# A change to a kernel

A Trainium2 kernel in Tile for eight cores. Each change is traced through the code before it is run; then its result is given, and at the end why.

## The inputs

From the reference program:

~~~python
D_MODEL = 1024
BATCH = 1
SEQ = 256
DEPTH = 2
GRID_W = 64
CTX_LEN = 256
M_HEADS = 4
M_DQK = 128
M_DV = 256
M_CHUNK = 64
M_QK = M_HEADS * M_DQK
M_V = M_HEADS * M_DV
M_GATES = 2 * 2 * M_HEADS
A_HEADS = 8
A_KV_HEADS = 2
A_GROUP = A_HEADS // A_KV_HEADS
A_HD = 128
A_Q = A_HEADS * A_HD
A_KV = A_KV_HEADS * A_HD
Q_BLOCK = 128
ROPE_THETA = 10000.0
C_WIDTH = D_MODEL
CONV_K = 3
D_FF = 4 * D_MODEL
N_MOD = 6
EPS = 1e-6
COL_SIZES = (M_QK, M_QK, M_V, M_V, M_GATES, A_Q, A_KV, A_KV, C_WIDTH, C_WIDTH, C_WIDTH, D_MODEL, D_MODEL, D_MODEL)
IN_COLS = sum(COL_SIZES)
kernel_name = 'hybrid_mlstm_gqa_shortconv_prefix_block'
_drawn_inputs = setup_float32
def setup_float32(seed: int = 0) -> dict:
    key = jax.random.key(0)
    ks = jax.random.split(key, 24)
    nrm = jax.random.normal
    f32 = jnp.float32
    ib = 0.1 * nrm(ks[8], (DEPTH, 2, 1, M_HEADS), f32)
    fb = 3.0 + jnp.linspace(0.0, 3.0, M_HEADS, dtype=f32)[None, None, None, :] + 0.1 * nrm(ks[9], (DEPTH, 2, 1, M_HEADS), f32)
    return {
        'x': nrm(ks[0], (BATCH, SEQ, D_MODEL), f32),
        'c': nrm(ks[1], (BATCH, D_MODEL), f32),
        'ctx': nrm(ks[2], (BATCH, CTX_LEN, D_MODEL), f32),
        'c_ctx': nrm(ks[3], (D_MODEL,), f32),
        'w_ada': nrm(ks[4], (DEPTH, D_MODEL, N_MOD * D_MODEL), f32) * (0.5 * D_MODEL ** -0.5),
        'b_ada': 0.02 * nrm(ks[5], (DEPTH, N_MOD * D_MODEL), f32),
        'norm1': 1.0 + 0.05 * nrm(ks[6], (DEPTH, D_MODEL), f32),
        'norm2': 1.0 + 0.05 * nrm(ks[7], (DEPTH, D_MODEL), f32),
        'w_in': nrm(ks[10], (DEPTH, D_MODEL, IN_COLS), f32) * D_MODEL ** -0.5,
        'mlstm_gate_b': jnp.concatenate([ib, fb], axis=2),
        'mlstm_norm': 1.0 + 0.05 * nrm(ks[11], (DEPTH, M_V), f32),
        'q_norm': 1.0 + 0.05 * nrm(ks[12], (DEPTH, A_HD), f32),
        'k_norm': 1.0 + 0.05 * nrm(ks[13], (DEPTH, A_HD), f32),
        'conv_w': nrm(ks[14], (DEPTH, CONV_K, C_WIDTH), f32) * CONV_K ** -0.5,
        'w_proj_m': nrm(ks[15], (DEPTH, M_V, D_MODEL), f32) * M_V ** -0.5,
        'w_proj_a': nrm(ks[16], (DEPTH, A_Q, D_MODEL), f32) * A_Q ** -0.5,
        'w_proj_c': nrm(ks[17], (DEPTH, C_WIDTH, D_MODEL), f32) * C_WIDTH ** -0.5,
        'w_out': nrm(ks[18], (DEPTH, D_MODEL, D_MODEL), f32) * D_MODEL ** -0.5,
        'w_up': nrm(ks[19], (DEPTH, D_MODEL, D_FF), f32) * D_MODEL ** -0.5,
        'w_down': nrm(ks[20], (DEPTH, D_FF, D_MODEL), f32) * D_FF ** -0.5,
        'final_norm': 1.0 + 0.05 * nrm(ks[21], (D_MODEL,), f32),
    }
def setup_float32(seed=0):
    import zlib
    import numpy as np
    out = dict(_drawn_inputs(seed))
    spreads = {}
    factors = {'mlstm_norm': 8.0, 'q_norm': 8.0, 'k_norm': 8.0}
    for name, (base, spread) in spreads.items():
        noise = np.random.default_rng([zlib.crc32(name.encode()), seed]).standard_normal(out[name].shape)
        drawn = base * np.exp(spread * noise) if base else spread * noise
        out[name] = __import__('jax').numpy.asarray(drawn.astype(out[name].dtype))
    for name, factor in factors.items():
        out[name] = (out[name] * factor).astype(out[name].dtype)
    return out
def setup_inputs():
    return {k: jnp.asarray(v).astype(jnp.bfloat16) for k, v in setup_float32(0).items()}
~~~

## The kernel

This version passes the check below. Parts that the changes do not touch are left out, as marked.

~~~python
import numpy as np
import concourse.bass as bass
from concourse import mybir
BF = mybir.dt.bfloat16
F32 = mybir.dt.float32
AF = mybir.ActivationFunctionType
OP = mybir.AluOpType
AX = mybir.AxisListType
EPS = 1e-6
COL = dict(mq=0, mk=512, mv=1024, mo=2048, mg=3072, aq=3088, ak=4112, av=4368,
           u=4624, gb=5648, gc=6672, ga=7696, gB=8720, gC=9744)
GROUPS = [list(range(8))]
NEG = -1.0e30
def input_shard_spec():
    return {}
def _tables():
    pos = np.arange(256)
    inv = 10000.0 ** (-np.arange(32, dtype=np.float32) / 32.0)
    ang = np.stack([pos // 64, pos % 64], -1).astype(np.float32)[:, :, None] * inv.astype(np.float32)
    cs, sn = np.cos(ang), np.sin(ang)
    cosf = np.stack([cs, cs], 2).reshape(256, 128)
    sinf = np.stack([-sn, sn], 2).reshape(256, 128)
    rope = np.stack([cosf, sinf], 1).reshape(2, 128, 2, 128).transpose(1, 0, 2, 3)
# ... lines 24 to 35 left out
def kernel(tc, ins, outs):
    K(tc, ins, outs).run()
class K:
    def __init__(self, tc, ins, outs):
        self.tc, self.ins, self.outs, self.nc = tc, ins, outs, tc.nc
        self.last_mm = {}
    def mm(self, out, lhsT, rhs, start, stop, key):
        tc, nc = self.tc, self.nc
        i = nc.tensor.matmul(out, lhsT, rhs, start=start, stop=stop)
        self._chain(i, key)
        return i
    def tr(self, out, in_, ident, key):
        i = self.nc.tensor.transpose(out, in_, ident)
        self._chain(i, key)
        return i
    def _chain(self, i, key):
        k = id(key)
        if k in self.last_mm and not getattr(self, "ordered", False):
            self.tc.add_manual_dep(i.ins, self.last_mm[k][0].ins.name, mybir.DependencyInfo(
                mybir.DependencyClass.NoSync, mybir.DependencyReason.DATA), reason="bank order")
        self.last_mm[k] = (i, key)
    def psum(self, dt=F32):
        self.np_ = getattr(self, "np_", 0) + 1
        n = 512 if dt == F32 else 1024
        return self.pp.tile([128, n], dt, name=f"ps{self.np_}", tag="ps")
    def warm(self, n):
        p = self.psum()
        for _ in range(n):
            self.mm(p[:], self.ones[:], self.ones[:].unsqueeze(1).to_broadcast([128, 4, 128]), True, True, p)
    def sb(self, shape, dt, name, tag=None, bufs=None):
        kw = {}
        if bufs:
            kw["bufs"] = bufs
        return self.pool.tile(shape, dt, name=name, tag=tag or name, **kw)
    def keep(self, shape, dt, name):
        d = self.__dict__.setdefault("kept", {})
        if name not in d:
            d[name] = self.sb(shape, dt, name)
        return d[name]
    def rsqrt(self, ms, name):
        y = self.sb(list(ms.shape), F32, name + "y", tag="nwy", bufs=2)
        self.nc.gpsimd.tensor_scalar(y[:], ms, EPS, None, op0=OP.add)
        self.nc.gpsimd.tensor_tensor(y[:], y[:], self.mhalf[:].to_broadcast(list(ms.shape)), op=OP.pow)
        return y
    def rsqrt_act(self, src, shape, scale, name):
        x = self.sb(shape, F32, name + "l", tag="lnx", bufs=2)
        y = self.sb(shape, F32, name + "e", tag="lny", bufs=2)
        self.nc.scalar.activation(x[:], src, AF.Sqrt, bias=self.eps[:, 0:1], scale=scale)
        self.nc.vector.reciprocal(y[:], x[:])
        return y
    def act_table(self, f, dep=None):
        d = self.sb([128, 1], F32, "tdum", bufs=2)
        self.nc.scalar.activation(d[:], self.eps[:] if dep is None else dep, f, scale=0.0, bias=self.eps[:, 0:1])
    def run(self):
        tc, nc, ins = self.tc, self.nc, self.ins
        self.pid = pid = nc.partition_id()
        self.head = pid // 2
        self.half = pid % 2
        with tc.tile_pool(name="sb", bufs=1) as self.pool, \
                tc.tile_pool(name="w", bufs=1) as self.wp, \
                tc.tile_pool(name="ps", bufs=8, space=bass.MemoryType.PSUM) as self.pp:
            self.body()
    def after(self, inst, dep):
        self.tc.add_manual_dep(inst.ins, dep.ins.name, mybir.DependencyInfo(
            mybir.DependencyClass.Sync, mybir.DependencyReason.DATA), reason="DMA queue order")
    def ld(self, out, in_, gate=None):
        i = self.nc.sync.dma_start(out=out, in_=in_)
        if gate is not None:
            self.after(i, gate)
        return i
    def load_win(self, l, names, gate=None):
        nc, ins, wp, pid = self.nc, self.ins, self.wp, self.pid
        w = ins["w_in"]
        W = self.W
        def src(c0, off, n):
            return w[l, :, bass.ds(off + c0, n)].rearrange("(k p) c -> p k c", p=128)
        for nm in names:
            n = dict(mg=16, mv=256, mo=256, at=384).get(nm, 128)
            W[nm] = wp.tile([128, 8, n], BF, name=f"w{nm}{l}", tag="w" + nm)
            if nm == "mg":
                self.ld(W[nm][:], w[l, :, 3072:3088].rearrange("(k p) c -> p k c", p=128), gate)
            elif nm == "at":
                kv = (pid // 4) * 128
                for j, (sn, off) in enumerate((("aq", pid * 128), ("ak", kv), ("av", kv))):
                    self.ld(W["at"][:, :, j * 128:(j + 1) * 128], src(COL[sn], off, 128), gate)
            elif nm[0] == "m":
                self.ld(W[nm][:], src(COL[nm], self.head * n, n), gate)
            else:
                self.ld(W[nm][:], src(COL[nm], pid * 128, 128), gate)
    def load_post(self, l, names, gate=None):
        nc, ins, wp, pid = self.nc, self.ins, self.wp, self.pid
        W = self.W
        for nm in names:
            if nm[0] == "p":
                W[nm] = wp.tile([128, 8, 128], BF, name=f"w{nm}{l}", tag="w" + nm)
                src = ins["w_proj_" + nm[1]][l, :, bass.ds(pid * 128, 128)].rearrange("(k p) c -> p k c", p=128)
            elif nm == "out":
                W[nm] = wp.tile([128, 8, 1024], BF, name=f"wout{l}", tag="wout")
                for h in range(2):
                    self.ld(W[nm][:, 4 * h:4 * h + 4, :], ins["w_out"][l, h * 512:(h + 1) * 512, :].rearrange("(k p) c -> p k c", p=128), gate[h] if type(gate) is tuple else gate)
                continue
            elif nm == "up":
                W[nm] = wp.tile([128, 8, 512], BF, name=f"wup{l}", tag="wup")
                src = ins["w_up"][l, :, bass.ds(pid * 512, 512)].rearrange("(k p) c -> p k c", p=128)
            else:
                W[nm] = wp.tile([128, 4, 1024], BF, name=f"wdown{l}", tag="wdown")
                src = ins["w_down"][l, bass.ds(pid * 512, 512), :].rearrange("(j p) c -> p j c", p=128)
            self.ld(W[nm][:], src, gate)
    def load_ada(self, l, c0, n, parts, gate=None):
        o = 0
        for t in parts:
            m = t.shape[2]
            self.ld(t, self.ins["w_ada"][l, :, bass.ds(self.pid * n + (c0 + o), m)].rearrange("(k p) c -> p k c", p=128), gate)
            o += m
    def mods(self, parts, bias, dst):
        n = sum(t.shape[2] for t in parts) // 128
        pm = self.psum()
        i = 0
        for t in parts:
            for u in range(t.shape[2] // 128):
                for k in range(8):
                    self.mm(pm[:, i * 2:i * 2 + 2], t[:, k, u * 128:(u + 1) * 128], self.sc[:, k, :], k == 0, k == 7, pm)
                i += 1
        m = self.sb([128, n, 2], F32, f"mods{n}")
        self.last = self.nc.vector.tensor_tensor(m[:], pm[:, 0:2 * n].rearrange("p (a b) -> p a b", b=2), bias.unsqueeze(2).to_broadcast([128, n, 2]), op=OP.add)
        self.bcast(dst, m[:], "R p a b -> S p R a b")
        return m
    def body(self):
# ... lines 164 to 167 left out
        self.W = {}
        ENG = mybir.EngineType
# ... lines 170 to 172 left out
        adaA = self.wp.tile([128, 8, 256], BF, name="adaA", tag="wmo")
# ... lines 174 to 187 left out
        self.rope = sb([128, 2, 2, 128], F32, "rope")
# ... lines 189 to 193 left out
        with tc.manual_schedule(engines={ENG.PE, ENG.Activation, ENG.DVE, ENG.SP, ENG.Pool}):
# ... lines 195 to 208 left out
            with tc.collective(replica_groups=GROUPS, shared_outs=[self.modA[:]], sems=1) as cc:
# ... lines 210 to 246 left out
                D = sb([128, 2, 4, 128], BF, "D", tag="GS")
# ... lines 248 to 288 left out
        G = sb([128, 8, 2], F32, "G00")
# ... lines 290 to 297 left out
        self.gb = sb([128, 2], F32, "gb")
# ... lines 299 to 317 left out
        with tc.manual_schedule(engines={ENG.PE, ENG.Pool}):
# ... lines 319 to 321 left out
            adaB = self.wp.tile([128, 8, 512], BF, name="adaB", tag="wup")
            self.load_ada(0, 2048, 512, [adaB[:]])
            with tc.collective(replica_groups=GROUPS, shared_outs=[B0[nm][:] for nm in ("yc", "ya", "ym")] + [self.modB0[:]], sems=4) as cc:
                self.cc, self.sem_i = cc, 0
                W1 = {}
                def swap(f):
                    W0, self.W = self.W, W1
                    f()
                    self.W = W0
                def late():
                    late_setup()
                    self.load_post(0, ("out",), self.last_tm)
                def modb0():
                    self.mods([adaB[:]], self.cols[:, 18:22], self.modB0)
                    self.make_G(0, 1)
                    self.load_post(0, ("up", "down"))
                self.load_post(0, ("pc", "pa", "pm"))
                for _ in self.mixers(0, B0, {"late": late, "mod": modb0}):
                    pass
        with tc.manual_schedule(engines={ENG.PE, ENG.Pool, ENG.DVE, ENG.Activation}):
            B0.update(C0 := self.ybufs(0))
            B1 = {"xn1_%d" % s: sb([128, 8, 256], BF, f"xn1_{s}_1", tag=f"X{s}") for s in range(2)}
            with tc.collective(replica_groups=GROUPS, shared_outs=[t[:] for t in C0.values()] + [t[:] for t in B1.values()] + [self.modB1[:]], sems=11) as cc:
                self.cc, self.sem_i = cc, 0
                self.act_table(AF.Sqrt, self.th[:, 2, 0:1])
                shift_rows, s1, s2, stat2, up, down, fin = self.post(0, B0)
                xn = [None, None]
                swap(lambda: self.load_win(1, ("at", "u"), self.last_th))
                s1()
                shift_rows(0)
                s2(0)
                s2(1)
                stat2(0)
                shift_rows(1)
                stat2(1)
                self.gains(1)
                self.warm(2)
                ada1 = [self.wp.tile([128, 8, c], BF, name=f"ada1{t}", tag=t) for t, c in (("wmo", 256), ("wgC", 128), ("wgB", 128), ("wga", 128), ("wmq", 128))]
                parts = [t[:] for t in ada1]
                self.load_ada(1, 0, 768, parts, self.last_r2)
                swap(lambda: self.load_win(1, ("gc", "gb", "mk", "mg")))
                up(0)
                up(1, (0,))
                down(0)
                self.mods(parts, self.cols[:, 22:28], self.modB1)
                self.make_G(1, 0)
                self.make_G(1, 1)
                swap(lambda: self.load_win(1, ("mq", "mv", "mo")))
                up(1, (1,))
                xn[0] = fin(0)
                def n0():
                    self.norm_ag(0, xn[0], 1, 0, 32, B1["xn1_0"])
                down(1, {1: n0})
                self.warm(3)
                swap(lambda: self.load_win(1, ("gC", "gB", "ga"), self.last_xn))
                xn0 = self.last_xn
                def ctx():
                    xn[1] = fin(1)
                def ctx2():
                    self.norm_ag(1, xn[1], 1, 0, 32, B1["xn1_1"])
                    swap(lambda: self.load_post(1, ("out",), (xn0, self.last_xn)))
                self.W = W1
                self.xres = xn
                l1 = self.mixers(1, B1, {"ctx": ctx, "ctx2": ctx2})
                next(l1)
            for nm in ("yc", "ya", "ym"):
                B1[nm] = sb([128, 8, 256], BF, f"{nm}1", tag=nm)
            with tc.collective(replica_groups=GROUPS, shared_outs=[B1[nm][:] for nm in ("yc", "ya", "ym")], sems=3) as cc:
                self.cc, self.sem_i = cc, 0
                next(l1, None)
            B1.update(C1 := self.ybufs(1))
            with tc.collective(replica_groups=GROUPS, shared_outs=[t[:] for t in C1.values()], sems=8) as cc:
                self.cc, self.sem_i = cc, 0
                self.act_table(AF.Sqrt, self.th[:, 2, 0:1])
                shift_rows, s1, s2, stat2, up, down, fin = self.post(1, B1)
                xf = [None, None]
                s1()
                shift_rows(0)
                s2(0)
                s2(1)
                stat2(0)
                shift_rows(1)
                stat2(1)
                self.warm(2)
                up(0), up(1, (0,)), down(0), up(1, (1,)), down(1)
                for s in range(2):
                    xf[s] = fin(s)
            fin = [sb([128, 8, 128], BF, f"fin{s}", tag=("yc", "ya")[s]) for s in range(2)]
            rr = [sb([128, 8, 16], F32, f"rr{s}") for s in range(2)]
            with tc.collective(replica_groups=GROUPS, shared_outs=[f[:] for f in fin + rr], sems=4) as cc:
                self.cc, self.sem_i = cc, 0
# ... lines 413 to 431 left out
    def ybufs(self, l):
        sb = self.sb
        T = 256 if l == 0 else 128
        B = {}
# ... lines 436 to 441 left out
    def bcast(self, dst, src, pat, kind="repeat"):
        return self.bcast_ap(dst[:], dst, src, pat, kind)
    def bcast_ap(self, dst_ap, dst, src, pat, kind="repeat"):
        cc = self.cc
        s = cc.sems[self.sem_i]
        self.sem_i += 1
        inc = cc.remote_dma_broadcast_einops(dst_ap, src, remote_sem=s, **{kind: pat})
        cc.wait_inc(s, inc, acquire=[dst_ap])
# ... lines 450 to 457 left out
    def make_G(self, l, which):
        j = 0 if which == 0 else 3
        g0 = (28 if which == 0 else 44) + l * 8
        G = self.sb([128, 8, 2], F32, f"G{l}{which}")
        gc = self.cols[:, g0:g0 + 8].unsqueeze(2).to_broadcast([128, 8, 2])
        if l == 0:
            self.nc.vector.scalar_tensor_tensor(G[:], self.modcol(l, j + 1), 1.0, gc, op0=OP.add, op1=OP.mult)
        else:
            self.nc.gpsimd.tensor_scalar(G[:], self.modcol(l, j + 1), 1.0, None, op0=OP.add)
            self.nc.gpsimd.tensor_tensor(G[:], G[:], gc, op=OP.mult)
        self.G[l, which] = G
# ... lines 469 to 475 left out
    def stat(self, x, t):
        return self.rsqrt_act(self.sumsq(x, t)[:, 0:t], [128, t], 1.0 / 1024, "st")
    def norm_ag(self, s, x, l, which, t, dst, ms=None):
        nc, sb = self.nc, self.sb
        ms = s if ms is None else ms
        bc = lambda ap: ap[:, :, ms:ms + 1].to_broadcast([128, 8, t])
        xg = sb([128, 8, 32], F32, "nxg", tag="mg0", bufs=2)
        nc.gpsimd.tensor_tensor(xg[:, :, 0:t], x[:], bc(self.G[l, which][:]), op=OP.mult)
        r = self.stat(x, t)
        nc.vector.tensor_tensor(xg[:, :, 0:t], xg[:, :, 0:t], r[:].unsqueeze(1).to_broadcast([128, 8, t]), op=OP.mult)
        xb = sb([128, 8, t], BF, "nxb", tag=f"nxb{t}", bufs=2)
        self.last_xn = nc.vector.tensor_tensor(xb[:], xg[:, :, 0:t], bc(self.modcol(l, 0 if which == 0 else 3)), op=OP.add)
        self.bcast_ap(dst[:].rearrange("p k (r t) -> p k r t", r=8), dst, xb[:], "R p k t -> S p k R t")
    def gains(self, l):
        sb, g = self.sb, self.nc.gpsimd
        self.GC = GC = sb([128, 2, 2, 128], F32, "GC")
        self.GS = GS = sb([128, 2, 2, 128], F32, "GS")
        qg = self.qkg[:, l, :, :]
        for i in range(2):
            g.tensor_tensor(GC[:, i], self.rope[:, i, 0, :].unsqueeze(1).to_broadcast([128, 2, 128]), qg, op=OP.mult)
        qgv = qg.rearrange("p j (a h f) -> p (j a) h f", a=2, h=2)
        for i in range(2):
            for h in range(2):
                sv = self.rope[:, i, 1, :].rearrange("p (a h f) -> p a h f", a=2, h=2)[:, :, h, :]
                for j in range(2):
                    g.tensor_tensor(GS[:, i, j].rearrange("p (a h f) -> p a h f", a=2, h=2)[:, :, h, :], sv, qgv[:, 2 * j:2 * j + 2, 1 - h, :], op=OP.mult)
    def mixers(self, l, B, hooks):
        nc, tc, sb, psum, W, mm = self.nc, self.tc, self.sb, self.psum, self.W, self.mm
        full = l == 0
        ns = 2 if full else 1
# ... lines 506 to 508 left out
        v, a_, g = nc.vector, nc.scalar, nc.gpsimd
        v2 = lambda ap: ap.rearrange("p (s t) -> p s t", s=2)
        st = {}
        xo = sb([128, 8, 2, 128], BF, f"xo{l}", tag="xo")
        SI = sb([128, 2, 512], F32, f"rSI{l}", tag="rSI")
        SP, IT = SI[:, 0, :], SI[:, 1, :]
        kT = sb([128, 512], BF, "kT")
        qT = sb([128, 2, 128], BF, "qT")
        VA = self.keep([128, 4, 257], BF, "VA")
        wgx = self.keep([128, 8, 128], BF, "wgx")
        ssq = sb([128, 8], F32, "ssq")
        if l == 0:
            v.memset(wgx[:], 0.0)
            g.memset(VA[:, :, 256:257], 1.0)
        g.memset(SI[:], 0.0)
        if not full:
            g.memset(ssq[:], 1.0)
        def own():
            self.last_xo = v.tensor_copy(xo[:, :, 0, :], xl[:, :, bass.ds(self.half * 128, 128)])
            if full:
                v.tensor_copy(xo[:, :, 1, :], xc[:, :, bass.ds(self.half * 128, 128)])
        def gates(i):
            if "wg" not in st:
                st["wg"] = 1
                wv = W["mg"][:].rearrange("p k (d t h) -> p k t d h", d=2, t=2)
                v.tensor_copy(wgx[:].rearrange("p k (t d m) -> p k t d m", t=2, d=2)[:, :, :, :, 0:1], wv[:, :, :, :, bass.ds(self.head, 1)])
            pg = st["pg", i] = psum()
            for k in range(8):
                mm(pg[:, 0:256], wgx[:, k, :], seg[i][:, k, :], k == 0, k == 7, pg)
        def gates_act(*segs):
            for i in segs:
                pg, o = st["pg", i], i * 256
                a_.activation(SP[0:1, o:o + 256], pg[64:65, 0:256], AF.Softplus, bias=self.ngb[64:65, l:l + 1], scale=-1.0)
                a_.activation(SP[32:33, o:o + 256], pg[96:97, 0:256][:, ::-1], AF.Softplus, bias=self.ngb[96:97, l:l + 1], scale=-1.0)
            for i in segs:
                pg, o = st["pg", i], i * 256
                a_.activation(IT[0:1, o:o + 256], pg[0:1, 0:256], AF.Identity, bias=self.gb[0:1, l:l + 1])
                a_.activation(IT[32:33, o:o + 256], pg[32:33, 0:256][:, ::-1], AF.Identity, bias=self.gb[32:33, l:l + 1])
        def chain():
            self.act_table(AF.Exp, SP[:, 0:1])
            with tc.high_priority():
                NB = sb([128, 512], F32, "rNB")
                v.tensor_tensor_scan(NB[:], self.onef[:].to_broadcast([128, 512]), SP[:], 0.0, op0=OP.mult, op1=OP.add)
                A = sb([128, 512], F32, "rA")
                v.tensor_tensor(A[:], IT[:], NB[:], op=OP.add)
            Q = sb([128, 2, 512], F32, f"rQ{l}", tag="rQ")
            with tc.high_priority():
                TA = self.TA
# ... lines 557 to 561 left out
            OWN = self.keep([128, 2, 2, 128], F32, "rOWN")
            if l == 0:
                g.memset(OWN[:], 0.0)
            def pick(e, q):
                q4 = Q[:, q, :].rearrange("p (s t) -> p s t", s=2)
                e.tensor_copy(OWN[0:1, q], q4[0:1, :, bass.ds(self.half * 128, 128)])
                e.tensor_copy(OWN[32:33, q, :, ::-1], q4[32:33, :, bass.ds((1 - self.half) * 128, 128)])
# ... lines 569 to 576 left out
            st.update(OWN=OWN)
        def split_rows(c0):
            A, TA, c1 = st["A"], self.TA, c0 + 256
            a_.copy(TA[0:1, c0:c1], A[0:1, c0:c1])
            a_.copy(TA[32:33, c0:c1], A[32:33, c0:c1][:, ::-1])
            g.tensor_tensor(TA[64:65, c0:c1], A[0:1, c0:c1], TA[0:1, c0:c1], op=OP.subtract)
            g.tensor_tensor(TA[96:97, c0:c1], A[32:33, c0:c1][:, ::-1], TA[32:33, c0:c1], op=OP.subtract)
        def chain_lat():
            NB = st["NB"] = sb([128, 512], F32, "rNB")
            A = st["A"] = sb([128, 512], F32, "rA")
            Q = sb([128, 2, 512], F32, "rQ1", tag="rQ")
            OWN = st["OWN"] = self.keep([128, 2, 2, 128], F32, "rOWN")
            r = slice(0, 33)
            v.tensor_tensor_scan(NB[r, 256:512], self.onef[r].to_broadcast([33, 256]), SP[r, 256:512], 0.0, op0=OP.mult, op1=OP.add)
            v.tensor_tensor(A[r, 256:512], IT[r, 256:512], NB[r, 256:512], op=OP.add)
            v.tensor_tensor_scan(Q[r, 0, 256:512], A[r, 256:512], A[r, 256:512], NEG, op0=OP.max, op1=OP.max)
            for q, src in ((0, Q[:, 0, 256:512]), (1, NB[:, 256:512])):
                v.tensor_copy(OWN[0:1, q, 1, :], src[0:1, bass.ds(self.half * 128, 128)])
                v.tensor_copy(OWN[32:33, q, 1, ::-1], src[32:33, bass.ds((1 - self.half) * 128, 128)])
            split_rows(256)
        def chain_ctx():
            NB, A, OWN = st["NB"], st["A"], st["OWN"]
            r = slice(0, 33)
            mc = sb([128, 2], F32, "mc")
            v.tensor_tensor_scan(NB[r, 0:256], self.onef[r].to_broadcast([33, 256]), SP[r, 0:256], 0.0, op0=OP.mult, op1=OP.add)
            v.scalar_tensor_tensor(A[r, 0:256], NB[r, 0:256], NB[r, 255:256], IT[r, 0:256], op0=OP.subtract, op1=OP.add)
            v.tensor_reduce(mc[r, 0:1], A[r, 0:256], axis=AX.X, op=OP.max)
            g.tensor_scalar(mc[r, 1:2], NB[r, 255:256], -1.0, None, op0=OP.mult)
            split_rows(0)
            v.tensor_scalar(OWN[r, 0, 1, :], OWN[r, 0, 1, :], mc[r, 0:1], mc[r, 1:2], op0=OP.max, op1=OP.max)
            v.tensor_copy(self.TM[r, 1, :], OWN[r, 0, 1, :])
            self.last_tm = v.tensor_tensor(self.TM[64:97, 1, :], OWN[r, 0, 1, :], self.TM[r, 1, :], op=OP.subtract)
            v.tensor_tensor(OWN[r, 1, 1, :], OWN[r, 1, 1, :], OWN[r, 0, 1, :], op=OP.subtract)
        def mk(i):
            pk = psum()
            for k in range(8):
                mm(pk[:, 0:256], W["mk"][:, k, :], seg[i][:, k, :], k == 0, k == 7, pk)
            a_.copy(kT[:, i * 256:(i + 1) * 256], pk[:, 0:256])
        def mq():
            pq = psum()
            for k in range(8):
                mm(pq[:, 0:128 * ns], W["mq"][:, k, :], xo[:, k, 0:ns, :], k == 0, k == 7, pq)
            a_.activation(qT[:, 0:ns, :], pq[:, 0:128 * ns].rearrange("p (s t) -> p s t", t=128), AF.Copy, scale=128.0 ** -0.5)
        def mv(i):
            pv = psum()
            for j in range(2):
                for k in range(8):
                    mm(pv[:, j * 256:(j + 1) * 256], seg[i][:, k, j * 128:(j + 1) * 128], W["mv"][:, k, :], k == 0, k == 7, pv)
            a_.copy(VA[:, 2 * i:2 * i + 2, 0:256], pv[:].rearrange("p (j c) -> p j c", j=2))
        QK = sb([128, 4, 2, 128], BF, "QK")
        vA = sb([128, 4, 128], BF, "vA")
        qkT = sb([128, 2, 4, 128], BF, "qkT")
        def at(s):
            junk = sb([128, 128], F32, "junk")
            pa = []
            c0 = 0 if (full or s == 0) else 128
            for j in range(2):
                i = 2 * s + j
                p = psum()
                for k in range(8):
                    mm(p[:, c0:384], (xl, xc)[s][:, k, j * 128:(j + 1) * 128], W["at"][:, k, c0:384], k == 0, k == 7, p)
                pa.append(p)
                if c0 == 0:
                    a_.activation(junk[:], p[:, 0:128], AF.Square, scale=128.0 ** -0.5, accum_out=ssq[:, 2 * i:2 * i + 1])
                a_.activation(junk[:], p[:, 128:256], AF.Square, scale=128.0 ** -0.5, accum_out=ssq[:, 2 * i + 1:2 * i + 2])
                a_.copy(vA[:, i, :], p[:, 256:384])
            ra = self.rsqrt(ssq[:, 4 * s:4 * s + 4], "ra")
            qg = self.qkg[:, l, :, :]
            if s == 0:
                XN = st["XN"] = sb([128, 2, 2, 128], F32, "XN")
            for j2 in range(2):
                for j in range(c0 // 128, 2):
                    src, r = pa[j2][:, j * 128:(j + 1) * 128], ra[:, 2 * j2 + j:2 * j2 + j + 1]
                    if s == 0:
                        v.tensor_scalar(XN[:, j2, j, :], src, r, None, op0=OP.mult)
                    else:
                        v.scalar_tensor_tensor(QK[:, 2 + j2, j, :], src, r, qg[:, j, :], op0=OP.mult, op1=OP.mult)
        def rope():
            XN = st["XN"]
            XA = sb([128, 2, 2, 128], F32, "XA")
            XB = sb([128, 2, 2, 128], F32, "XB")
            f = lambda ap: ap.rearrange("p a b (x h f) -> p (a b x) h f", x=2, h=2)
            g.tensor_tensor(f(XB[:])[:, :, 0, :], f(XN[:])[:, :, 1, :], f(self.GS[:])[:, :, 0, :], op=OP.mult)
            (v if full else g).tensor_tensor(f(XB[:])[:, :, 1, :], f(XN[:])[:, :, 0, :], f(self.GS[:])[:, :, 1, :], op=OP.mult)
            v.tensor_tensor(XA[:], XN[:], self.GC[:], op=OP.mult)
            v.tensor_tensor(QK[:, 0:2], XA[:], XB[:], op=OP.add)
        def at_t():
            pt = psum(BF)
            for i in range(4):
                for j in range(2):
                    if j == 0 and not full and i >= 2:
                        continue
                    self.tr(pt[:, (j * 4 + i) * 128:(j * 4 + i + 1) * 128], QK[:, i, j, :], self.ident[:], pt)
            nq = 4 if full else 2
            v.tensor_copy(qkT[:, 0, 0:nq, :], pt[:, 0:128 * nq].rearrange("p (i t) -> p i t", t=128))
            a_.copy(qkT[:, 1], pt[:, 512:1024].rearrange("p (i t) -> p i t", t=128))
        def conv_mm():
            pgc, pu, pgb = psum(), psum(), psum()
            for nm, p in (("gc", pgc), ("u", pu), ("gb", pgb)):
                for i in range(ns):
                    for k in range(8):
                        mm(p[:, i * 256:(i + 1) * 256], W[nm][:, k, :], (xl, xc)[i][:, k, :], k == 0, k == 7, p)
            sv2 = lambda p: p[:, 0:n].rearrange("p (s t) -> p s t", t=256)
            gcs = sb([128, 2, 256], F32, "gcs")
            a_.copy(gcs[:, 0:ns, :], sv2(pgc))
            cu = self.keep([128, 2, 258], F32, "cu")
            if l == 0:
                g.memset(cu[:], 0.0)
            v.tensor_tensor(cu[:, 0:ns, 1:257], sv2(pu), gcs[:, 0:ns, :], op=OP.mult)
            cw = lambda kk: self.cols[:, 68 + 3 * l + kk:69 + 3 * l + kk]
            ct = sb([128, 2, 256], F32, "ctmp")
            a_.activation(ct[:, 0:ns, :], cu[:, 0:ns, 1:257], AF.Copy, scale=cw(1))
            v.scalar_tensor_tensor(ct[:, 0:ns, :], cu[:, 0:ns, 0:256], cw(0), ct[:, 0:ns, :], op0=OP.mult, op1=OP.add)
            v.scalar_tensor_tensor(ct[:, 0:ns, :], cu[:, 0:ns, 2:258], cw(2), ct[:, 0:ns, :], op0=OP.mult, op1=OP.add)
            yc = sb([128, 512], BF, "yc_s")
            v.tensor_tensor(yc[:, 0:n].rearrange("p (s t) -> p s t", t=256), ct[:, 0:ns, :], sv2(pgb), op=OP.mult)
            st["yc"] = yc
        def conv_out():
            self.bcast(B["yc"], st["yc"][:, 0:n], "R p f -> S p R f")
        sc = 128.0 ** -0.5
        P = sb([128, 4, 512], BF, f"P{l}", tag="P")
        mx = sb([128, 4], F32, "mx")
        den = sb([128, 4], F32, "den")
        def scores(*tiles):
            kTf = qkT[:, 1].rearrange("p i t -> p (i t)")
            for i in tiles:
                s0, nk = (0, 512) if i < 2 else (256, 256)
                p = psum()
                pv_ = p[:, 0:nk]
                mm(pv_, qkT[:, 0, i, :], kTf[:, s0:s0 + nk], True, True, p)
                v.tensor_reduce(mx[:, i:i + 1], pv_, axis=AX.X, op=OP.max)
                v.tensor_scalar(mx[:, i:i + 1], mx[:, i:i + 1], -sc, None, op0=OP.mult)
                a_.activation(P[:, i, 0:nk], pv_, AF.Exp, bias=mx[:, i:i + 1], scale=sc, accum_out=den[:, i:i + 1])
                v.reciprocal(den[:, i:i + 1], den[:, i:i + 1])
                v.tensor_scalar(P[:, i, 0:nk], P[:, i, 0:nk], den[:, i:i + 1], None, op0=OP.mult)
        PT = sb([128, 4, 256], BF, "PT")
        PTc = sb([128, 2, 256], BF, "PTc")
        def p_t():
            p = psum(BF)
            for i in range(2):
                for kt in range(4):
                    self.tr(p[:, kt * 256 + i * 128:kt * 256 + (i + 1) * 128], P[:, i, kt * 128:(kt + 1) * 128], self.ident[:], p)
            v.tensor_copy(PT[:].rearrange("p k q -> p (k q)"), p[:])
            if full:
                p = psum(BF)
                for i in range(2):
                    for kt in range(2):
                        self.tr(p[:, kt * 256 + i * 128:kt * 256 + (i + 1) * 128], P[:, 2 + i, kt * 128:(kt + 1) * 128], self.ident[:], p)
                a_.copy(PTc[:].rearrange("p k q -> p (k q)"), p[:, 0:512])
        def pv_mm():
            py = psum()
            for kt in range(4):
                mm(py[:, 0:256], vA[:, kt, :], PT[:, kt, :], kt == 0, kt == 3, py)
            if full:
                for kt in range(2):
                    mm(py[:, 256:512], vA[:, 2 + kt, :], PTc[:, kt, :], kt == 0, kt == 1, py)
            ya = sb([128, 512], BF, "ya_s")
            a_.copy(ya[:, 0:n], py[:, 0:n])
            self.bcast(B["ya"], ya[:, 0:n], "R p f -> S p R f")
        og = sb([128, 2, 256], F32, "og")
        def mo():
            po = psum()
            for i in range(ns):
                for k in range(8):
                    mm(po[:, i * 256:(i + 1) * 256], xo[:, k, i, :], W["mo"][:, k, :], k == 0, k == 7, po)
            a_.activation(og[:, 0:ns, :], po[:, 0:n].rearrange("p (s t) -> p s t", t=256), AF.Tanh, scale=0.5)
            g.tensor_scalar(og[:, 0:ns, :], og[:, 0:ns, :], 0.5, 0.5, op0=OP.mult, op1=OP.add)
            g.tensor_tensor(og[:, 0:ns, :], og[:, 0:ns, :], self.mgain[:, l:l + 1, :].to_broadcast([128, ns, 256]), op=OP.mult)
        flo = sb([128, 2, 2], F32, "flo")
        def columns():
            pc = psum()
            OWN = st["OWN"]
            for d in range(2):
                for i in range(ns):
                    mm(pc[:, d * 2 + i:d * 2 + i + 1], OWN[:, 1, 1 - i, :], self.sel[:, d:d + 1], True, True, pc)
            a_.activation(flo[:, :, 0:ns], pc[:, 0:4].rearrange("p (d s) -> p d s", d=2)[:, :, 0:ns], AF.Exp)
        def s_mm():
            pS = psum()
            if full:
                pS2 = psum()
                mm(pS[:, 0:256], kT[:, 0:128], qT[:, ::-1, :], True, True, pS)
                mm(pS[:, 256:512], kT[:, 128:256], qT[:], True, True, pS)
                mm(pS2[:, 0:128], kT[:, 256:384], qT[:, 0, :], True, True, pS2)
                mm(pS2[:, 128:256], kT[:, 384:512], qT[:, 0, :], True, True, pS2)
                st["S"] = ((pS, 512), (pS2, 256))
            else:
                for i in range(4):
                    mm(pS[:, i * 128:(i + 1) * 128], kT[:, i * 128:(i + 1) * 128], qT[:, 0, :], True, True, pS)
                st["S"] = ((pS, 512),)
        E = [sb([128, 768], BF, f"E{d}") for d in range(2)]
        def weights(d):
            TA, TM = self.TA, self.TM
            on = self.nsel[:, d, :]
            pR = psum()
            def blk(p, c0, w, i):
                mm(p[:, c0:c0 + w], TA[:, i * 128:(i + 1) * 128], self.selb[:, d:d + 1].to_broadcast([128, w]), False, False, p)
            if full:
                mm(pR[:, 0:256], on, TM[:], True, False, pR)
                blk(pR, 0, 256, 0)
                mm(pR[:, 0:128], self.ident[:], self.mask[:, d, 0, :], False, True, pR)
                mm(pR[:, 256:512], on, TM[:, ::-1, :], True, False, pR)
                blk(pR, 256, 256, 1)
                mm(pR[:, 384:512], self.ident[:], self.mask[:, d, 1, :], False, True, pR)
                pR2 = psum()
                mm(pR2[:, 0:256], on, TM[:, 1:2, :].to_broadcast([128, 2, 128]), True, False, pR2)
                blk(pR2, 0, 128, 2)
                blk(pR2, 128, 128, 3)
                mm(pR2[:, 0:256], self.ident[:], self.mask[:, d, :, :], False, True, pR2)
                R = (pR, pR2)
            else:
                mm(pR[:], on, TM[:, 1:2, :].to_broadcast([128, 4, 128]), True, False, pR)
                for i in range(4):
                    blk(pR, i * 128, 128, i)
                mm(pR[:, 256:512], self.ident[:], self.mask[:, d, :, :], False, True, pR)
                R = (pR,)
            c = 0
            for (S, w), p in zip(st["S"], R):
                a_.activation(E[d][:, c:c + w], p[:, 0:w], AF.Exp)
                v.tensor_tensor(E[d][:, c:c + w], S[:, 0:w], E[d][:, c:c + w], op=OP.mult)
                c += w
        dn = sb([128, 2, 2], F32, "dn")
        HM = sb([128, 2, 256], F32, "HM")
        hs = sb([128, 2], F32, "hs")
        YM = sb([128, 2, 256], BF, "YM")
        num = {}
        def num_mm(d, s):
            p = psum()
            if s == 0:
                bl = ((128, 0), (256, 1), (512, 2), (640, 3)) if full else ((0, 0), (128, 1), (256, 2), (384, 3))
            else:
                bl = ((0, 0), (384, 1))
            for b, (c0, i) in enumerate(bl):
                mm(p[:, 0:257], E[d][:, c0:c0 + 128], VA[:, i, :], b == 0, b == len(bl) - 1, p)
            num[d, s] = p
        def combine():
            for s in range(ns):
                for d in range(2):
                    v.tensor_copy(dn[:, s, d:d + 1], num[d, s][:, 256:257])
            dd = dn[:, 0:ns, :]
            v.scalar_tensor_tensor(dd, dd, -1.0, dd, op0=OP.mult, op1=OP.max)
            v.tensor_tensor(dd, dd, flo[:, :, 0:ns].rearrange("p d s -> p s d"), op=OP.max)
            v.reciprocal(dd, dd)
            for s in range(ns):
                a_.activation(HM[:, s, :], num[0, s][:, 0:256], AF.Copy, scale=dn[:, s, 0:1])
                v.scalar_tensor_tensor(HM[:, s, :], num[1, s][:, 0:256], dn[:, s, 1:2], HM[:, s, :], op0=OP.mult, op1=OP.add)
                hj = sb([128, 256], F32, "hj")
                a_.activation(hj[:], HM[:, s, :], AF.Square, scale=0.0625, accum_out=hs[:, s:s + 1])
            rh = self.rsqrt(hs[:, 0:ns], "rh")
            for s in range(ns):
                v.scalar_tensor_tensor(YM[:, s, :], HM[:, s, :], rh[:, s:s + 1], og[:, s, :], op0=OP.mult, op1=OP.mult)
        def ym_out():
            pt = psum(BF)
            for s in range(ns):
                for dv in range(2):
                    c0 = (dv * ns + s) * 128
                    self.tr(pt[:, c0:c0 + 128], YM[:, s, dv * 128:(dv + 1) * 128], self.ident[:], pt)
            yms = sb([128, 512], BF, "ym_s")
            self.last_ym = a_.copy(yms[:, 0:n], pt[:, 0:n])
            self.bcast(B["ym"], yms[:, 0:n], "R p f -> S p R f")
        self.th = sb([128, 3, 512], F32, "th")
        def branch(b):
            nm = ("gC", "gB", "ga")[b]
            p = psum()
            for i in range(ns):
                for k in range(8):
                    mm(p[:, i * 256:(i + 1) * 256], W[nm][:, k, :], (xl, xc)[i][:, k, :], k == 0, k == 7, p)
            self.last_th = a_.activation(self.th[:, b, 0:n], p[:, 0:n], AF.Tanh, scale=0.5)
        hook = lambda nm: hooks.get(nm, lambda: None)()
        if full:
            gates(0), gates(1)
            gates_act(0, 1)
            own()
            chain()
            self.gains(0)
            mk(0), mk(1), mq()
            mv(0), mv(1)
            at(0)
            rope()
            s_mm(), weights(0), weights(1), columns()
            at(1)
            hook("late")
            conv_mm(), conv_out()
# ... lines 859 to 861 left out
            num_mm(0, 1), num_mm(1, 1)
            scores(0, 1)
            mo()
            scores(2, 3)
            combine()
            branch(0)
            p_t()
            pv_mm()
            ym_out()
            branch(1)
            branch(2)
        else:
            own()
            conv_mm()
            hooks["ctx"]()
            gates(1)
            mk(1)
            hooks["ctx2"]()
            self.act_table(AF.Softplus, kT[:, 256:257])
            gates_act(1)
            chain_lat()
            mq()
            at(0)
            yield
            conv_out()
            gates(0)
            gates_act(0)
            self.act_table(AF.Exp, SP[:, 0:1])
            chain_ctx()
            self.load_post(1, ("pc", "pa", "pm", "up", "down"), self.last_tm)
            at(1)
            mk(0)
            rope()
            mv(1)
            s_mm(), weights(0), weights(1), columns()
            at_t()
            mv(0)
            scores(0, 1)
            num_mm(0, 0), num_mm(1, 0)
            mo()
            combine()
            branch(0)
            p_t()
            pv_mm()
            branch(1)
            ym_out()
            branch(2)
    def post(self, l, B):
        nc, sb, psum, W, mm = self.nc, self.sb, self.psum, self.W, self.mm
        v, a_, g = nc.vector, nc.scalar, nc.gpsimd
        full = l == 0
        T = 256 if full else 128
        t = T // 8
        def cols(ap, s):
            if full:
                return ap[:, s * 256:(s + 1) * 256]
            return ap.rearrange("p (r q t) -> p r q t", r=8, q=2)[:, :, s, :]
        def ymk(s, h, dv):
            if full:
                y = B["ym"][:].rearrange("p r (v s t) -> p r v s t", v=2, s=2)
                return y[:, 2 * h:2 * h + 2, dv, s, :]
            y = B["ym"][:].rearrange("p r (v a q t) -> p r v a q t", v=2, a=4, q=2)
            return y[:, 2 * h:2 * h + 2, dv, :, s, :]
# ... lines 925 to 955 left out
        def prep(gate):
            self.after(g.tensor_copy(spad[:, :, 0:65:64], self.modcol(l, 3)), gate)
            g.tensor_tensor(gG[:], self.modcol(l, 2), self.G[l, 1][:], op=OP.mult)
            for s in range(2):
                xG[s] = sb([128, 8, t], F32, f"xG{s}", tag=("rNB", "rA")[s])
                g.tensor_tensor(xG[s][:], xold(s), bc(self.G[l, 1][:], s), op=OP.mult)
        def shift_rows(h):
            p = psum()
            for k in range(8):
                mm(p[0:65, 0:256], spad[:, k, :], W["up"][:, k, h * 256:(h + 1) * 256], k == 0, k == 7, p)
            a_.copy(brow[0:65, h * 256:(h + 1) * 256], p[0:65, 0:256])
# ... lines 967 to 989 left out
        def stat2(s):
            ps = self.sumsq(newx[s], t)
            sr = sb([128, t], BF, "srow", bufs=2)
            a_.activation(sr[:], ps[:, 0:t], AF.Sqrt, bias=self.eps[:, 0:1], scale=1.0 / 1024)
            self.bcast(B["sr%d" % s], sr[:], "R p t -> S p R t")
            y = sb([128, t], F32, "r2", bufs=2)
            v.tensor_scalar(y[:], ps[:, 0:t], 1.0 / 1024, EPS, op0=OP.mult, op1=OP.add)
            self.last_r2 = v.reciprocal(y[:], y[:])
            gr[s] = grt[:, s]
            g.tensor_tensor(gr[s], y[:].unsqueeze(1).to_broadcast([128, 8, t]), bc(self.modcol(l, 5), s), op=OP.mult)
        hh = {}
        def up(s, half=(0, 1)):
            if 0 in half:
                hh[s] = sb([128, 4, 256], BF, f"hh{s}", tag=("XA", "XB")[s])
            h = hh[s]
            for jj in half:
                p = psum()
                for j2 in range(2):
                    j = jj * 2 + j2
                    for k in range(8):
                        mm(p[:, j2 * T:(j2 + 1) * T], W["up"][:, k, j * 128:(j + 1) * 128], B["xn2_%d" % s][:, k, :], j2 == 0 and k == 0, False, p)
                for j2 in range(2):
                    j, b0 = jj * 2 + j2, 64 * ms(s)
                    mm(p[:, j2 * T:(j2 + 1) * T], brow[b0:b0 + 1, j * 128:(j + 1) * 128], B["sr%d" % s][b0:b0 + 1].rearrange("p r t -> p (r t)"), False, j2 == 1, p)
                rl = sb([128, 512], F32, f"rl{jj}", tag=("XN", "QK")[jj])
                a_.activation(rl[:, 0:2 * T], p[:, 0:2 * T], AF.Relu)
                self.last_h = v.tensor_tensor(h[:, jj * 2:jj * 2 + 2, 0:T], p[:, 0:2 * T].rearrange("p (j t) -> p j t", j=2),
                                rl[:, 0:2 * T].rearrange("p (j t) -> p j t", j=2), op=OP.mult)
        def down(s, mid=None):
            self.partial(s, lambda ct: [(W["down"][:, j, ct * 128:(ct + 1) * 128], hh[s][:, j, 0:T]) for j in range(4)], B["rb%d" % s], T, mid)
        def fin(s):
            p = psum()
            r = B["rb%d" % s]
            for k in range(8):
                mm(p[:, 0:T], self.ident[:], r[:, k].rearrange("p c t -> p (c t)"), k == 0, k == 7, p)
            xn = sb([128, 8, t], F32, f"xf{s}_{l}", tag=f"xres{s}")
            v.tensor_tensor(xn[:], p[:, 0:T].rearrange("p (c t) -> p c t", c=8), gr[s], op=OP.mult)
            v.tensor_tensor(xn[:], xn[:], newx[s][:], op=OP.add)
            return xn
        return shift_rows, stage1, stage2, stat2, up, down, fin
    def partial(self, s, f, dst, T, mid=None):
        nc, sb, psum, mm = self.nc, self.sb, self.psum, self.mm
        snd = sb([128, 8, 256], BF, "snd", bufs=2)
# ... lines 1033 to 1046 left out
~~~

## The check

Each version is built for the chip and then run in the instruction-level simulator with its race detector on. The run must end, and the outputs must be finite and agree with the reference within bounds. A version can fail by a data race, a semaphore race, a deadlock, NaN or inf, wrong values, a read of memory that it has not written, or a refusal by the build. The simulator fills memory that was never written with NaN and refuses most reads of bytes that still belong to an earlier tile. Tile gives a tile its slot at its first write; tiles of one tag take their slots in the order in which the code first writes them, while other ready work may be reordered; a deadlock over slots is found when the kernel is built.

## Change 1, to the kernel above

~~~diff
--- before.py
+++ after.py
@@ -346,40 +346,39 @@
                 self.act_table(AF.Sqrt, self.th[:, 2, 0:1])
                 shift_rows, s1, s2, stat2, up, down, fin = self.post(0, B0)
                 xn = [None, None]
-                swap(lambda: self.load_win(1, ("at", "u"), self.last_th))
                 s1()
+                swap(lambda: self.load_win(1, ("at",), self.last_mb))
                 shift_rows(0)
                 s2(0)
                 s2(1)
+                shift_rows(1)
                 stat2(0)
-                shift_rows(1)
+                up(0, (0,))
                 stat2(1)
-                self.gains(1)
-                self.warm(2)
                 ada1 = [self.wp.tile([128, 8, c], BF, name=f"ada1{t}", tag=t) for t, c in (("wmo", 256), ("wgC", 128), ("wgB", 128), ("wga", 128), ("wmq", 128))]
                 parts = [t[:] for t in ada1]
                 self.load_ada(1, 0, 768, parts, self.last_r2)
-                swap(lambda: self.load_win(1, ("gc", "gb", "mk", "mg")))
-                up(0)
+                swap(lambda: self.load_win(1, ("gc", "u", "gb", "mg")))
+                up(0, (1,))
+                self.gains(1)
                 up(1, (0,))
                 down(0)
                 self.mods(parts, self.cols[:, 22:28], self.modB1)
                 self.make_G(1, 0)
                 self.make_G(1, 1)
-                swap(lambda: self.load_win(1, ("mq", "mv", "mo")))
+                swap(lambda: self.load_win(1, ("mk", "mq", "mv")))
                 up(1, (1,))
                 xn[0] = fin(0)
                 def n0():
                     self.norm_ag(0, xn[0], 1, 0, 32, B1["xn1_0"])
                 down(1, {1: n0})
                 self.warm(3)
-                swap(lambda: self.load_win(1, ("gC", "gB", "ga"), self.last_xn))
-                xn0 = self.last_xn
+                swap(lambda: self.load_win(1, ("mo", "gC", "gB", "ga"), self.last_snd))
                 def ctx():
                     xn[1] = fin(1)
                 def ctx2():
                     self.norm_ag(1, xn[1], 1, 0, 32, B1["xn1_1"])
-                    swap(lambda: self.load_post(1, ("out",), (xn0, self.last_xn)))
+                    swap(lambda: self.load_post(1, ("pc", "pa", "pm", "up"), self.last_xn))
                 self.W = W1
                 self.xres = xn
                 l1 = self.mixers(1, B1, {"ctx": ctx, "ctx2": ctx2})
@@ -399,11 +398,11 @@
                 shift_rows(0)
                 s2(0)
                 s2(1)
+                shift_rows(1)
                 stat2(0)
-                shift_rows(1)
+                up(0, (0,))
                 stat2(1)
-                self.warm(2)
-                up(0), up(1, (0,)), down(0), up(1, (1,)), down(1)
+                up(0, (1,)), up(1, (0,)), down(0), up(1, (1,)), down(1)
                 for s in range(2):
                     xf[s] = fin(s)
             fin = [sb([128, 8, 128], BF, f"fin{s}", tag=("yc", "ya")[s]) for s in range(2)]
@@ -527,11 +526,10 @@
             self.last_xo = v.tensor_copy(xo[:, :, 0, :], xl[:, :, bass.ds(self.half * 128, 128)])
             if full:
                 v.tensor_copy(xo[:, :, 1, :], xc[:, :, bass.ds(self.half * 128, 128)])
+        def gate_w():
+            wv = W["mg"][:].rearrange("p k (d t h) -> p k t d h", d=2, t=2)
+            v.tensor_copy(wgx[:].rearrange("p k (t d m) -> p k t d m", t=2, d=2)[:, :, :, :, 0:1], wv[:, :, :, :, bass.ds(self.head, 1)])
         def gates(i):
-            if "wg" not in st:
-                st["wg"] = 1
-                wv = W["mg"][:].rearrange("p k (d t h) -> p k t d h", d=2, t=2)
-                v.tensor_copy(wgx[:].rearrange("p k (t d m) -> p k t d m", t=2, d=2)[:, :, :, :, 0:1], wv[:, :, :, :, bass.ds(self.head, 1)])
             pg = st["pg", i] = psum()
             for k in range(8):
                 mm(pg[:, 0:256], wgx[:, k, :], seg[i][:, k, :], k == 0, k == 7, pg)
@@ -626,7 +624,7 @@
         QK = sb([128, 4, 2, 128], BF, "QK")
         vA = sb([128, 4, 128], BF, "vA")
         qkT = sb([128, 2, 4, 128], BF, "qkT")
-        def at(s):
+        def at(s, xn=True):
             junk = sb([128, 128], F32, "junk")
             pa = []
             c0 = 0 if (full or s == 0) else 128
@@ -641,6 +639,11 @@
                 a_.activation(junk[:], p[:, 128:256], AF.Square, scale=128.0 ** -0.5, accum_out=ssq[:, 2 * i + 1:2 * i + 2])
                 a_.copy(vA[:, i, :], p[:, 256:384])
             ra = self.rsqrt(ssq[:, 4 * s:4 * s + 4], "ra")
+            st["at", s] = pa, ra, c0
+            if xn:
+                at_xn(s)
+        def at_xn(s):
+            pa, ra, c0 = st["at", s]
             qg = self.qkg[:, l, :, :]
             if s == 0:
                 XN = st["XN"] = sb([128, 2, 2, 128], F32, "XN")
@@ -699,14 +702,20 @@
         den = sb([128, 4], F32, "den")
         def scores(*tiles):
             kTf = qkT[:, 1].rearrange("p i t -> p (i t)")
+            sp = {}
             for i in tiles:
                 s0, nk = (0, 512) if i < 2 else (256, 256)
                 p = psum()
                 pv_ = p[:, 0:nk]
                 mm(pv_, qkT[:, 0, i, :], kTf[:, s0:s0 + nk], True, True, p)
                 v.tensor_reduce(mx[:, i:i + 1], pv_, axis=AX.X, op=OP.max)
+                sp[i] = pv_, nk
+            for i in tiles:
                 v.tensor_scalar(mx[:, i:i + 1], mx[:, i:i + 1], -sc, None, op0=OP.mult)
+                pv_, nk = sp[i]
                 a_.activation(P[:, i, 0:nk], pv_, AF.Exp, bias=mx[:, i:i + 1], scale=sc, accum_out=den[:, i:i + 1])
+            for i in tiles:
+                pv_, nk = sp[i]
                 v.reciprocal(den[:, i:i + 1], den[:, i:i + 1])
                 v.tensor_scalar(P[:, i, 0:nk], P[:, i, 0:nk], den[:, i:i + 1], None, op0=OP.mult)
         PT = sb([128, 4, 256], BF, "PT")
@@ -716,7 +725,9 @@
             for i in range(2):
                 for kt in range(4):
                     self.tr(p[:, kt * 256 + i * 128:kt * 256 + (i + 1) * 128], P[:, i, kt * 128:(kt + 1) * 128], self.ident[:], p)
-            v.tensor_copy(PT[:].rearrange("p k q -> p (k q)"), p[:])
+            PTf = PT[:].rearrange("p k q -> p (k q)")
+            v.tensor_copy(PTf[:, 0:512], p[:, 0:512])
+            a_.copy(PTf[:, 512:1024], p[:, 512:1024])
             if full:
                 p = psum(BF)
                 for i in range(2):
@@ -811,10 +822,11 @@
         def combine():
             for s in range(ns):
                 for d in range(2):
-                    v.tensor_copy(dn[:, s, d:d + 1], num[d, s][:, 256:257])
+                    v.tensor_scalar(dn[:, s, d:d + 1], num[d, s][:, 256:257], flo[:, d, s:s + 1], None, op0=OP.max)
+            for s in range(ns):
+                for d in range(2):
+                    v.scalar_tensor_tensor(dn[:, s, d:d + 1], num[d, s][:, 256:257], -1.0, dn[:, s, d:d + 1], op0=OP.mult, op1=OP.max)
             dd = dn[:, 0:ns, :]
-            v.scalar_tensor_tensor(dd, dd, -1.0, dd, op0=OP.mult, op1=OP.max)
-            v.tensor_tensor(dd, dd, flo[:, :, 0:ns].rearrange("p d s -> p s d"), op=OP.max)
             v.reciprocal(dd, dd)
             for s in range(ns):
                 a_.activation(HM[:, s, :], num[0, s][:, 0:256], AF.Copy, scale=dn[:, s, 0:1])
@@ -843,6 +855,7 @@
             self.last_th = a_.activation(self.th[:, b, 0:n], p[:, 0:n], AF.Tanh, scale=0.5)
         hook = lambda nm: hooks.get(nm, lambda: None)()
         if full:
+            gate_w()
             gates(0), gates(1)
             gates_act(0, 1)
             own()
@@ -872,6 +885,7 @@
             branch(2)
         else:
             own()
+            gate_w()
             conv_mm()
             hooks["ctx"]()
             gates(1)
@@ -881,30 +895,34 @@
             gates_act(1)
             chain_lat()
             mq()
-            at(0)
+            at(0, False)
             yield
             conv_out()
             gates(0)
             gates_act(0)
             self.act_table(AF.Exp, SP[:, 0:1])
             chain_ctx()
-            self.load_post(1, ("pc", "pa", "pm", "up", "down"), self.last_tm)
+            self.load_post(1, ("out",), self.last_tm)
+            at_xn(0)
+            rope()
             at(1)
             mk(0)
-            rope()
             mv(1)
-            s_mm(), weights(0), weights(1), columns()
             at_t()
+            s_mm()
+            weights(0)
+            scores(0, 1)
+            weights(1), columns()
+            mo()
             mv(0)
-            scores(0, 1)
             num_mm(0, 0), num_mm(1, 0)
-            mo()
+            p_t()
             combine()
+            pv_mm()
             branch(0)
-            p_t()
-            pv_mm()
             branch(1)
             ym_out()
+            self.load_post(1, ("down",), self.last_ym)
             branch(2)
     def post(self, l, B):
         nc, sb, psum, W, mm = self.nc, self.sb, self.psum, self.W, self.mm
~~~

### Trace

1. Hunks in order.
- Post(0) drive: the "at" load is gated by `self.last_mb`; `shift_rows(1)` goes before `stat2(0)`; `up(0)` is split around `stat2(1)`; `gains(1)` moves later; `warm(2)` goes. Loads of u, mk, mo, pc/pa/pm/up are regrouped (tags wu, wmk, wmo, wpc, wpa, wpm, wup).
- Post(1) drive: the same `up` split, without `warm`.
- `gate_w` is cut out of `gates` (wgx, W["mg"]).
- `at` is split into `at` and `at_xn` (two PSUM tiles, tag nwy, XN).
- `scores` is split into three loops (mx, den, P, tag ps).
- `p_t`: the PT copy is shared by DVE and ACT on one bank.
- `combine`: dn is computed from num and flo column by column.
- Layer 1 mixer order: rope, at, scores, mo, mv and p_t move; out and down load later.

2. Gates. `self.last_mb` and `self.last_snd` are assigned by no printed line. post, stage1 and partial are partly left out, so their definitions cannot be checked. The load by `last_mb` follows `s1()`, and the one by `last_snd` follows `down(1, ...)`, which runs `partial`. `last_r2` is set in `stat2`, and both calls precede `load_ada`. `last_ym` is set in `ym_out`, immediately before the down load. `last_xn` is set by `norm_ag` in `ctx2`, one line before its use. `gate[h] if type(gate) is tuple else gate` accepts the single `last_tm`.

3. Is each W1 entry loaded before its reader? First phase of the layer 1 mixer: gate_w reads mg; conv_mm reads gc, u, gb; then mk, mq, at. All are loaded before `next(l1)`. Second phase: mv, mo, gC, gB, ga, also loaded. Post(1): pc, pa, pm, up come in `ctx2`; out after `chain_ctx`; down after `ym_out`. During `ctx2` self.W is already W1, and `swap` restores W1. No name is lost; `xn0` has no other printed reader.

4. Slots of the moved weights. wup holds layer 0's up until `up(1, (1,))`, which comes before `ctx2`, so its reload waits on finished work. wdown's last layer 0 reader is `down(1)`, well before the new load. wmo and wmq hold ada1 until `mods`; the loads of mq and mo follow `mods` in the code. wmk's last reader is layer 0's `mk`. wmg's last reader is the layer 0 wgx copy, so the layer 1 mg load has no later dependency, and the DVE wait in `gate_w` ahead of `conv_mm` can be met.

5. `up(0, (0,))` between the two `stat2` calls. It reads brow columns 0:256 from `shift_rows(0)`, xn2_0 from `s2(0)` and sr0 from `stat2(0)`. All are issued earlier, and each core sends sr0 before its PE asks for the others' rows, so no circle forms across cores. It creates hh[0] (tag XA) and rl0 (tag XN). `up(0, (1,))` skips creation, takes `h = hh[s]`, and writes blocks 2:4 from brow 256:512, which `shift_rows(1)` has written. Together 0:4 are written before `down(0)`. hh[0] is now live during `sumsq` of `stat2(1)`; sumsq is left out, so its tag cannot be read. The semaphore index is consumed in the same order: stat2(0), then stat2(1), as `up` broadcasts nothing.

6. `gains(1)`. It writes GC and GS on Pool; the readers are in `rope` of layer 1, which comes far later. The layer 0 readers are done. rope's table and qkg are constants. `warm` tiles are read by nothing, so their removal takes no value away.

7. `gate_w`. Layer 0: it is called just before `gates(0)`, where the old branch ran. Layer 1: it runs after `own()`, before `gates(1)`. wgx is a kept tile, and its zeros outside the four columns remain; the layer 0 gate matmuls precede on PE, and Tile tracks that WAR.

8. `at(0, False)` across the yield. pa holds two banks, ra one nwy slot of two. Between it and `at_xn(0)`: `gates(0)` takes one bank and `gates_act(0)` frees it; `chain_ctx` takes none. Could ra be overwritten? The next `rsqrt` is in `at(1)`, after `at_xn(0)`, and would take the other slot anyway. XN is written in `at_xn(0)`, before `rope`. rl0's last use of tag XN was in post(0). `at(1)` calls `at_xn(1)` at once, with c0 = 128, so only j = 1 is scaled: pa columns 128:256, which are written. `rope` writes QK[:, 0:2], `at(1)` writes QK[:, 2:4, 1]; both precede `at_t`, which skips j = 0, i ≥ 2.

9. `scores`. Layer 1, tiles 0 and 1: two matmuls into two banks, two maxima into separate mx columns, then the exponentials and the scaling. Every value matches the earlier form. Layer 0 banks: suppose all four num tiles are live; then p0, p1, po, p2 make eight, and p3 is the ninth. p0 is released by its Exp, which needs only its own mx, not p3; po is released by its Tanh. So p3 gets a slot. `scores(2, 3)` issues p2 and p3 with no dependence on `combine`, so the num tiles do not block it.

10. Layer 1 banks in the new order: pS, pR(0), score 0, score 1, pR(1), pc, po, pv, then num 0. The ninth, num 0, can take the slot of pR(0), whose Exp precedes `scores` in the code, or that of pS, freed by the product in `weights(1)`. Then num 1, the `p_t` tile and py find the score banks released. No wait points forward.

11. `p_t`. The BF16 tile of 1024 columns is 2048 bytes, one bank. DVE reads 0:512, ACT reads 512:1024. Can they collide? The Trainium skill's PSUM page says two engines on one bank and quadrant collide even on reads. Tile serializes a same-bank pair of two engines within a tensor, and both reads are of the one tile `p`. The halves cover kt 0,1 and kt 2,3, which makes all of PT. The outputs are in SBUF, so the rule on narrow PSUM writes does not apply.

12. `combine`. First pass: dn = max(num, flo). Second: max(-num, dn) = max(|num|, flo). Before: max(max(-num, num), flo), the same. The index `flo[:, d, s:s+1]` matches flo's (d, s) layout and gives a [128,1] F32 scalar. Each DVE instruction has one PSUM tensor input, within the PSUM page's limit. Same-engine read after write on dn is ordered by Tile. `columns()` fills flo before `combine` in both layers; ns = 1 reads only s = 0.

13. PE/DVE/ACT order at the tail of layer 1: num_mm, p_t, combine, pv_mm. p_t needs P from `scores`, issued earlier; pv_mm needs PT, copied before combine on both engines; mv(0) precedes num_mm; mo gives og before combine. Semaphore use stays yc, ya, ym, three of three. The down load is gated by an ACT copy that has no dependence on it.

14. Weighing. No printed line gives a fault. The riskiest new access is the shared read of the `p_t` bank, closed by the per-tensor bank ordering on tile `p`. What remains is unseen: `last_mb`, `last_snd`, and the tag used in `sumsq` while hh[0] is live. The forecast is that the version passes.

Verdict before the run: it passes the check (chance of passing: 86 in 100).

### Result

The version passed the check.

## Why change 1 passed

A near version read memory that it had not written, or went out of bounds:

~~~text
concourse.bass_interp.WorkerFailure: Worker process crashed during simulation: 1 (exit code 1), 2 (exit code 1), 3 (exit code 1), 4 (exit code 1), 5 (exit code 1), 6 (exit code 1), 7 (exit code 1), 8 (exit code 1)
Worker 1 raised RuntimeError: Attempt to read data for sbuf tensor og_1627 (id: 211) accessed memory that's potentially conflicting with
- xt1_1238 (line 69, id: 155)
(The other workers' errors are in this exception's `raised`, and on stderr.)
~~~

From that version to this one:

~~~diff
--- before.py
+++ after.py
@@ -914,9 +914,9 @@
             scores(0, 1)
             weights(1), columns()
+            mo()
             mv(0)
             num_mm(0, 0), num_mm(1, 0)
             p_t()
             combine()
-            mo()
             pv_mm()
             branch(0)
~~~

The place that could most easily have broken is `og`. `combine` reads it in `v.scalar_tensor_tensor(YM[:, s, :], HM[:, s, :], rh[:, s:s + 1], og[:, s, :], op0=OP.mult, op1=OP.mult)`, and only `mo` writes it: the Tanh activation on ACT, then two Pool operations. The change reorders the layer 1 branch. In it `mo()` stands after `weights(1), columns()` and before `combine()`, so in program order layer 1's `og` is written, and has its slot, before the read, and Tile makes the DVE read wait for Pool's last write.

The near version's only difference puts `mo()` after `combine()`. The read then comes first in program order. Its message names a read of `og_1627` that conflicts with `xt1_1238`: the bytes still belonged to another tile. The line that allocates `xt1` is not printed, so the way the two came to share bytes is unseen.

The deciding rule is the check's own: a tile gets its slot at its first write, and most reads of bytes that still belong to an earlier tile are refused. Tile takes the dependencies between accesses to one tile from the order in which the code lists them and cannot turn a read before a write into the reverse. On a chip the near version would likely multiply stale bytes into `YM`; not run.

The kernel before the change also called `mo()` ahead of `combine()`.

The trace in hindsight. The deciding one is step 13, "mo gives og before combine"; it is a single clause, while step 14 ranks the shared `p_t` bank as the riskiest access. The recount of step 10 agrees: eight tiles stand from pS to pv, and num 0 is the ninth. Steps 2, 5 and 14 left `last_mb`, `last_snd` and the tag inside `sumsq` open, since those lines are left out; the pass settles that the two gates exist and that `hh[0]` is not clobbered.

To carry over. When a change reorders calls that share a tile through a closure, list for each moved call the tiles it reads and those it writes, and check that the call that writes each of them still comes earlier in the code than the call that reads it.
